# A change to a kernel

A Trainium2 kernel in raw Bass. Each change is traced through the code before it is run; then its result is given, and at the end why.

## The inputs

From the reference program:

~~~python
D_MODEL = 1024
BATCH = 1
SEQ = 512
DEPTH = 1
GRID_W = 64
CTX_LEN = 256
EPS = 1e-6
NA_HEADS = 8
HEAD_DIM = 64
NA_WIDTH = NA_HEADS * HEAD_DIM
NA_ROWS = 8
NA_COLS = 16
ROPE_THETA = 10000.0
SSD_HEADS = 8
SSD_HEAD_DIM = 64
SSD_WIDTH = SSD_HEADS * SSD_HEAD_DIM
SSD_GROUPS = 2
SSD_STATE = 128
SSD_CONV = 3
SSD_CHUNK = 128
GN = SSD_GROUPS * SSD_STATE
XBC_WIDTH = SSD_WIDTH + 2 * GN
MIX_WIDTH = NA_WIDTH + SSD_WIDTH
IN_WIDTH = 3 * NA_WIDTH + SSD_WIDTH + XBC_WIDTH + 2 * SSD_HEADS
D_FF = 2816
FFN_CONV = 3
DEPTH_2 = 2
N_META = 16
ATT_BLOCK = 128
ATT_HEADS = 16
ATT_HEAD_DIM = 64
DN_HEADS = 8
DN_HEAD_DIM = 128
DN_CONV = 4
DN_CHUNK = 64
FFN_DIM = 2816
N_ATTN_LAYERS = (DEPTH_2 + 1) // 2
N_DN_LAYERS = DEPTH_2 // 2
ATT_HD = ATT_HEADS * ATT_HEAD_DIM
DN_HD = DN_HEADS * DN_HEAD_DIM
ATT_IN = 4 * ATT_HD + ATT_HEADS
DN_IN = 4 * DN_HD + 2 * DN_HEADS
NEG = -1e30
_drawn_inputs = setup_inputs
def setup_inputs(seed=0):
    out = dict(first_inputs(seed))
    for name, value in second_inputs(seed + 1).items():
        if name != "x":
            out[name + "_2"] = value
    return out
def setup_inputs(seed=0):
    import zlib
    import numpy as np
    out = dict(_drawn_inputs(seed))
    spreads = {}
    factors = {'rpb': 3.511, 'ssd_conv_b': 7.49, 'ssd_d': 4.266, 'ffn_conv_b': 8.0}
    for name, (base, spread) in spreads.items():
        noise = np.random.default_rng([zlib.crc32(name.encode()), seed]).standard_normal(out[name].shape)
        drawn = base * np.exp(spread * noise) if base else spread * noise
        out[name] = __import__('jax').numpy.asarray(drawn.astype(out[name].dtype))
    for name, factor in factors.items():
        out[name] = (out[name] * factor).astype(out[name].dtype)
    return out
~~~

## The kernel

This version passes the check below. Parts that the changes do not touch are left out, as marked.

~~~python
from contextlib import ExitStack
import numpy as np
import concourse.bass as bass
from concourse import mybir
F = mybir.dt.float32
R = mybir.dt.float32r
ALU = mybir.AluOpType
ACT = mybir.ActivationFunctionType
AX = mybir.AxisListType
D = 1024
KD = D // 128
S = 512
CT = 256
NM = 16
L = S + NM
EPS = 1e-6
# ... lines 17 to 20 left out
HALF = [(0, L // 2), (L // 2, L // 2)]
# ... lines 22 to 24 left out
LEVELS = [1, 2, 4, 8, 16, 32, 64]
COLS = [
# ... lines 27 to 32 left out
    ("b_forget", 16), ("q_norm", 1), ("k_norm", 1),
    ("dnc0", 24), ("dnc1", 24), ("dnc2", 24), ("dnc3", 24),
    ("dn_a_log", 8), ("dn_dt_bias", 8), ("dn_o_norm", 1),
    ("f0c0", 2 * NF), ("f0c1", 2 * NF), ("f0c2", 2 * NF),
    ("f1c0", 2 * NF), ("f1c1", 2 * NF), ("f1c2", 2 * NF),
]
COL = {}
NCOL = 0
# ... lines 41 to 48 stand in the diff
    CSTAT[_n] = NCST
    NCST += _w
class Queue:
    def __init__(self, sem):
        self.sem, self.n, self.ops = sem, 0, []
# ... lines 54 to 63 left out
    def play(self, eng):
# ... lines 65 to 73 left out
        for fn, deps, sem, by in self.ops:
# ... lines 75 to 79 left out
            if sem is not None:
                ins.then_inc(sem, by)
class Bank:
    def __init__(self, t):
        self.t, self.free = t, ()
def program(nc, io, stop=None):
    ctx = ExitStack()
    with ctx:
        nsem = [0]
        def sem():
            nsem[0] += 1
            return ctx.enter_context(nc.semaphore(f"s{nsem[0]}"))
        def landing():
            return [sem(), 0]
        def sbt(stack, name, shape, dt=F):
            return stack.enter_context(nc.sbuf_tensor("t_" + name, shape, dt))
        PE, AC, DV, PO, SP = (Queue(sem()) for _ in range(5))
        def now():
            return [(q.sem, q.n) for q in (PE, AC, DV, PO)]
        banks = [Bank(ctx.enter_context(nc.psum_tensor(f"ps{i}", [128, 512], F))) for i in range(8)]
        ring = [0]
        def take():
            for _ in range(8):
                b = banks[ring[0] % 8]
                ring[0] += 1
                if b.free is not None:
                    break
            assert b.free is not None, "every bank still has to be read"
            wait, b.free = b.free, None
            return b, wait
        def mm(out, lhsT, rhs, start, stop_, *deps, sig=False):
            return PE(lambda e: e.matmul(out, lhsT, rhs, start=start, stop=stop_), *deps, sig=sig)
        def tr(out, src, ident, *deps, sig=False):
            return PE(lambda e: e.transpose(out, src, ident), *deps, sig=sig)
        def act(out, src, fn, *deps, **kw):
            return AC(lambda e: e.activation(out, src, fn, **kw), *deps)
# ... lines 116 to 121 left out
        def stt(q, out, a, s, b, op0, op1, *deps):
            return q(lambda e: e.scalar_tensor_tensor(out=out, in0=a, scalar=s, in1=b, op0=op0, op1=op1), *deps)
# ... lines 124 to 127 left out
        def recip(out, src, *deps):
            return DV(lambda e: e.reciprocal(out, src), *deps)
        def negmax(out, src, *deps):
            return DV(lambda e: e.tensor_reduce(out, src, AX.X, ALU.max, negate=True), *deps)
        def running(out, one, src, *deps):
            return DV(lambda e: e.tensor_tensor_scan(out, one, src, 0.0, MUL, ADD), *deps)
        MUL, ADD, SUB = ALU.mult, ALU.add, ALU.subtract
        xT = sbt(ctx, "xT", [128, KD, L])
        cst = sbt(ctx, "cst", [128, NCST])
        vec = sbt(ctx, "vec", [128, NCOL])
        mod = sbt(ctx, "mod", [128, 48, 2])
# ... lines 139 to 146 stand in the diff
        rstd = sbt(ctx, "rstd", [128, S + CT + 4])
        sqb = [sbt(ctx, f"sqb{i}", [128, S + CT + 4]) for i in range(2)]
        def C(name, p=128, w=128):
            return cst[0:p, CSTAT[name]:CSTAT[name] + w]
        def col(name, i=0, n=1):
            a = COL[name][0] + i
            return vec[:, a:a + n]
        cst_in = SP.dma(cst[:, :], io["cst"], landing())
        vec_in = SP.dma(vec[:, :], io["vec"], landing())
        eps_in = fill(DV, eps[:, :], EPS)
        SETUP = [cst_in, vec_in, eps_in]
        panels = []
        def cols_of(w, starts, k0=0, kc=KD, kind="split"):
            panels.extend((kind, w, k0, kc, c) for c in starts)
        def chunks(c0, n):
            return range(c0, c0 + n, 128)
        def ffn_of(w_up, w_down):
# ... lines 164 to 174 stand in the diff
        cols_of(io["attn_in"], [D * j + 128 * p for p in range(8) for j in range(4)])
        cols_of(io["attn_out"], chunks(0, D))
        ffn_of(io["up2a"], io["down2a"])
        cols_of(io["dn_in"], [4112 - 128])
        for g in range(2):
            cols_of(io["dn_in"], [D * j + 512 * g + 128 * e for e in range(4) for j in range(3)])
        cols_of(io["dn_in"], chunks(3 * D, D))
# ... lines 182 to 192 left out
        def load(i):
            while at["dma"] <= min(i, len(panels) - 1):
                j = at["dma"]
                s = j % NRAW
                _, w, k0, kc, c0 = panels[j]
# ... lines 198 to 213 left out
        def modulate_next():
            j = at["split"]
            load(j)
            at["split"] += 1
            r = j % NRAW
            x = raw[r]
            t = tt(PO, x[:, :, :], x[:, :, :], cs[:, :, 0].unsqueeze(2).broadcast_to([128, KD, 128]), MUL, raw_in[j],
                   cs_ready)
# ... lines 222 to 228 stand in the diff
            def finish():
                b, wait = take()
                p = part_free[i] = mm(b.t[:, 0:1], part[i][:, :], C("ones", 128, 1), True, True, t, wait, sig=True)
                b.free = mod_tok[m] = ts(DV, mod[:, m, 0:1], b.t[:, 0:1], col("ada_b", m), None, ADD, None, p, vec_in)
            return finish
        def split(i):
            while at["nsplit"] <= i and at["split"] < len(panels) and panels[at["split"]][0] != "paced":
# ... lines 236 to 240 left out
        def put_off(step):
            later.append((at["use"], step))
        def flush(before=len(panels)):
            while later and later[0][0] < before:
                later.pop(0)[1]()
        behind = []
# ... lines 247 to 259 left out
        def gemm(n_chunks, kc, act_h, act_l, spans, consume, ready, keep=1, every=0):
            for m in range(n_chunks):
                i = at["use"]
                split(i + 1)
                s, (high, low) = split_at[i]
                sp = spans(m)
                bs = [take() for _ in sp]
                todo = []
                for ks in (range(kc // 2), range(kc // 2, kc)):
                    todo += [(k, wh, a, high) for k in ks for a in (act_h, act_l)]
                    todo += [(k, wl, act_h, low) for k in ks]
                for n, (k, w, a, wtok) in enumerate(todo):
                    for (b, wait), (t0, tn) in zip(bs, sp):
                        last = mm(b.t[:, 0:tn], w[s][:, k, :], a[:, k, t0:t0 + tn], n == 0, n == len(todo) - 1,
                                  wait if n == 0 else None, wtok, of(ready, k), sig=(n == len(todo) - 1))
# ... lines 275 to 310 stand in the diff
                sums.square(a, of(deps, c))()
            return sums.root(scale, dst, [of(deps, c) for c in range(len(src))], now())
        def halves(h, l, src, bias, *deps, q=None):
            q = q or DV
            if bias is None:
                a = act(h, src, ACT.Copy, *deps)
                return [a, tt(q, l, src, h.bitcast(F), SUB, a, *deps)]
# ... lines 318 to 329 left out
        def last16(name, hh_, hl_, spans, tiles, ready, stack, deps):
            n = sum(tn for _, tn in spans)
            x = sbt(stack, name, [128, n])
            done = []
# ... lines 334 to 340 left out
            for i, t0 in enumerate(tiles):
                t = tr(b.t[:, 32 * i:32 * i + 32], x[96:128, t0:t0 + 128], cst[96:128, at_id:at_id + 32], done, wait,
                       sig=(i == len(tiles) - 1))
            return b, b.t[:, 0:32 * len(tiles)].rearrange("p (c h) -> p c h", h=32)[:, :, 16:32], t
        def softplus(out, x, tmp, *deps):
# ... lines 346 to 350 left out
            t2 = act(c, a, ACT.Ln, t)
# ... lines 352 to 360 left out
        def to_features(dst, src, rows, deps, n=512):
            toks = []
            for c0 in range(0, KD, 4):
                b, wait = take()
                for j in range(4):
                    t = tr(b.t[:, j * rows:(j + 1) * rows], src[0:rows, (c0 + j) * 128:(c0 + j + 1) * 128],
                           C("ident", rows, rows), wait, deps, sig=(j == 3))
# ... lines 368 to 372 left out
        s1 = ExitStack()
# ... lines 374 to 380 left out
        hh = sbt(sa, "hh", [128, KD, S + CT], R)
        hl = sbt(sa, "hl", [128, KD, S + CT], R)
# ... lines 383 to 402 left out
        for i, (_, n, dst, t0) in enumerate(comes):
# ... lines 404 to 408 left out
        def modulation(m, w, wtok):
            b, wait = take()
            for k in range(KD):
                t = mm(b.t[:, 0:2], w[:, k, :], cs[:, k, :], k == 0, k == KD - 1, wtok, cs_ready, wait,
# ... lines 413 to 417 left out
        sums = Squares(S, KD), Squares(CT, KD)
# ... lines 419 to 445 left out
        h_ready = {c: [h_x[c], h_c[c]] for c in range(KD)}
# ... lines 447 to 452 left out
        both = [(0, S), (S, CT)]
# ... lines 454 to 460 left out
        def roped(dst, b, tok):
# ... lines 462 to 465 left out
            def rest():
                b2, wait = take()
                t = mm(b2.t[:, :], C("rope"), qs[i], True, True, a, wait, cst_in, sig=True)
# ... lines 469 to 491 left out
        b, bv, tok = last16("wdt", hh, hl, both, [128 * i for i in range(6)], h_ready, sc, after_v)
# ... lines 493 to 496 left out
        b.free = t
# ... lines 498 to 504 left out
        for i, t0 in enumerate(V_AT):
            b, wait = take()
            for m in range(4):
                t = tr(b.t[:, 128 * m:128 * m + 128], vT[:, m, t0:t0 + 128], C("ident"), wait, v_tok, sig=(m == 3))
# ... lines 509 to 511 left out
        bias = sbt(sc, "nab", [128, 4, 256])
        NSC = 3
# ... lines 514 to 531 left out
        def na_scores(i):
# ... lines 533 to 542 left out
            mm(b.t[:, 0:256], q, kT[p0:p0 + 64, h // 2, 8 * KS[j]:8 * KS[j] + 256], True, True, wait, qk_ready)
# ... lines 544 to 553 left out
        def na_turn(i):
# ... lines 555 to 557 left out
            for k in range(4):
                t = tr(b.t[:, 128 * k:128 * k + 128], s[:, 128 * k:128 * k + 128], C("ident"), wait, st[i],
# ... lines 560 to 616 left out
        hh = sbt(sa, "mh", [128, KD, S], R)
        hl = sbt(sa, "ml", [128, KD, S], R)
        mix_ready = {}
        for j in range(4):
            b, wait = take()
            for m in range(4):
                t = tr(b.t[:, 128 * m:128 * m + 128], otm[:, j, 128 * m:128 * m + 128], C("ident"), wait, na_done,
# ... lines 624 to 632 left out
        sb_ = ExitStack()
# ... lines 634 to 645 left out
        Cs = [sbt(sb_, f"Cs{i}", [128, 512]) for i in range(4)]
# ... lines 647 to 649 left out
        TOK = [128 * i for i in range(4)] + [S + 1, S + 129]
# ... lines 651 to 654 left out
        b, wait = take()
        bv = b.t[:, 0:96].rearrange("p (c h) -> p c h", h=16)
        mm(bv[:, :, 0:8], C("upper"), dA[:, :, 0:8], True, True, t, wait)
        t = mm(bv[:, :, 8:16], C("lower"), dA[:, :, 8:16], True, True, sig=True)
        cum_tok = copy(DV, cumc[:, :, :], bv, t, na_end)
        b.free = cum_tok
        b2, wait = take()
        bv2 = b2.t[:, 0:96].rearrange("p (c h) -> p c h", h=16)
        t = mm(bv2, C("ones"), dA[:, :, :], True, True, wait, dA_tok, sig=True)
        t1 = tt(DV, wend[:, :, :], bv2, cumc[:, :, :], SUB, t, cum_tok, na_end)
        cd = act(cdec[:, :, :], bv2, ACT.Exp, t, t1, na_end)
        b2.free = cd
# ... lines 667 to 669 left out
        for c in range(6):
            b, wait = take()
            b2, wait2 = take()
            for m in range(4):
                t = tr(b.t[:, 128 * m:128 * m + 128], xbc[:, m, TOK[c]:TOK[c] + 128], C("ident"), wait, xbc_tok[0],
                       sig=(m == 3))
            b.free = act(xtm[:, c, :], b.t[:, :], ACT.Copy, t, na_end)
            for m in range(2):
                t = tr(b2.t[:, 128 * m:128 * m + 128], xbc[:, 4 + m, TOK[c]:TOK[c] + 128], C("ident"), wait2, xbc_tok,
# ... lines 679 to 689 left out
        def state(d, c, first):
# ... lines 691 to 695 left out
            for g in range(2):
                t2 = mm(b.t[:, 256 * g:256 * g + 256], Btm[:, c, 128 * g:128 * g + 128],
# ... lines 698 to 718 left out
        seg_free, cs_free = [na_end, na_end], [na_end] * 4
        ph = {}
        tri = ["upper", "lower"]
        def y_prep(u):
            c, g = divmod(u, 2)
            i = c % 2
            if g == 0:
                toks = []
                for d in range(2):
                    toks.append(tt(PO, heads(x1[i][:, d, :]), heads(xtm[:, c, :]),
                                   over(dts[:, c, 8 * d:8 * d + 8], 64), MUL, xt_tok[c], x1_free[i], dt_tok))
                ph["x1", c] = toks
            b, wait = take()
            t = mm(b.t[:, 0:128], xbc[:, 4 + g, TOK[c]:TOK[c] + 128], xbc[:, 6 + g, TOK[c]:TOK[c] + 128], True, True,
                   wait, xbc_tok, sig=True)
            toks = []
# ... lines 735 to 740 stand in the diff
                for e in range(4):
                    hd = 8 * d + 4 * g + e
                    t = mm(b.t[:, 128 * e:128 * e + 128], dA[:, c, hd:hd + 1].to_broadcast([128, 128]), C(tri[d]),
                           True, True, wait, dA_tok, sig=(e == 3))
                s = []
                for e in range(4):
# ... lines 747 to 756 stand in the diff
                ct = tt(PO, h4(Cs[x][:, :]), h4(Cs[x][:, :]),
                        xbc[:, 6 + g, TOK[c]:TOK[c] + 128].unsqueeze(1).broadcast_to([128, 4, 128]), MUL, t1)
                ph["m", u, d] = [mt, ct]
            cb_free[u % 2] = [ph["m", u, 0], ph["m", u, 1]]
        def y_out(u):
# ... lines 762 to 776 left out
            for j in range(2):
                m = 2 * g + j
                dst = zs[:, m, 128 * c:128 * c + 128]
                t1 = stt(DV, yt[j][:, :], xbc[:, m, TOK[c]:TOK[c] + 128], col("ssd_d", m), b.t[:, 128 * j:128 * j + 128],
# ... lines 781 to 785 left out
        for _ in states():
# ... lines 787 to 812 left out
        sums = Squares(S, KD)
# ... lines 814 to 820 left out
        hh = sbt(sa, "fhh", [128, KD, S], R)
        hl = sbt(sa, "fhl", [128, KD, S], R)
        f_ready = normed(xl, S, lambda c: gain1[:, 2, c:c + 1], lambda c: mod[:, SH2 + c, 0:1],
                         lambda c: hh[:, c, 0:S], lambda c: hl[:, c, 0:S], x_tok, r, [gt, scan_end, (PE.sem, PE.n)])
        sb_ = ExitStack()
# ... lines 826 to 866 left out
        def both(m):
            return HALF
        def forgetting(hh, hl, h_ready, oh, ol, begin):
# ... lines 870 to 882 left out
            def gates():
                b, wait = take()
                b2, wait2 = take()
                for n, (t0, tn) in enumerate(TILES):
                    o = b2.t[0:16, 0:NM] if n == 0 else b.t[0:16, 128 * (n - 1):128 * n]
                    t2 = tr(o, lf[0:tn, n, :], C("ident", tn, tn), t, wait, wait2, sig=True)
                b2.free = act(cT[:, 0:NM], b2.t[0:16, 0:NM], ACT.Copy, t2, begin)
                b.free = act(cT[:, NM:L], b.t[0:16, 0:512], ACT.Copy, t2, begin)
                t3 = fill(DV, one[:, :], 1.0, begin)
                return running(cT[:, :], one[:, :], cT[:, :], t3, b.free, b2.free)
            c_tok = gates()
            sc.close()
            aq, ak, aog = ([sbt(sb_, f"{x}{i}", [128, L]) for i in range(2)] for x in ("aq", "ak", "aog"))
# ... lines 896 to 901 stand in the diff
            pts = [sbt(sb_, f"apt{i}", [128, 640]) for i in range(NPT)]
            otm = [sbt(sb_, f"aot{i}", [128, 5, 128]) for i in range(2)]
            rs = sbt(sb_, "ars", [128, 80])
            mx = sbt(sb_, "amx", [128, 80])
            start = [begin, c_tok]
            pair_free = [start, start]
            tq_free, tv_free = [start, start], [start]
            ready, q_cp = {}, {}
            def take_pair(p):
                s = p % 2
                def consume(m, bs, tok):
                    if m < 2:
                        sq = []
                        for (ap, t0, tn), b in zip(pair_view(bs), bs):
                            a1 = act((aq, ak)[m][s][:, t0:t0 + tn], ap, ACT.Copy, tok, pair_free[s])
                            b.free = act(tq[m][:, t0:t0 + tn], ap, ACT.Square, tok, tq_free[m])
# ... lines 918 to 924 stand in the diff
                            b.free = act(tv[:, t0:t0 + tn], ap, ACT.Copy, tok, tv_free[0])
                            cp.append(b.free)
                        put_off(lambda: values(cp))
                    else:
                        toks = []
                        for (ap, t0, tn), b in zip(pair_view(bs), bs):
# ... lines 931 to 956 stand in the diff
                    for n, (t0, tn) in enumerate(TILES):
                        o = b2.t[0:tn, 0:128] if n == 0 else b.t[:, 128 * (n - 1):128 * n]
                        t = tr(o, tv[:, t0:t0 + tn], C("ident"), wait, wait2, cp, sig=True)
                    tv_free[0] = t
                    b2.free = act(V[s][0:NM, 0, :], b2.t[0:NM, 0:128], ACT.Copy, t, pair_free[s])
                    b.free = act(V[s][:, 1:5, :], b.t[:, :].rearrange("p (n f) -> p n f", n=4), ACT.Copy, t,
# ... lines 963 to 968 left out
            def gate_of(h):
                toks = []
# ... lines 971 to 977 left out
            def scores(i):
# ... lines 979 to 983 left out
                nk = t0 + tn
                s = sco[i % NSC]
                cuts = [(0, nk)] if nk <= 512 else [(0, 272), (272, nk - 272)]
                t1 = []
# ... lines 988 to 994 stand in the diff
                if n == 4:
                    negc_free[h % 2] = t1
                t2 = tt(DV, s[0:tn, t0:nk], s[0:tn, t0:nk], C("causal", tn, tn), ADD, t1)
                t3 = negmax(mx[0:tn, i:i + 1], s[0:tn, 0:nk], t1, t2, start)
                st[i] = act(s[0:tn, 0:nk], s[0:tn, 0:nk], ACT.Exp, t3, bias=mx[0:tn, i:i + 1],
                            accum_out=rs[0:tn, i:i + 1])
            def turn(i):
# ... lines 1002 to 1005 left out
                toks = [t5]
                b2, wait2 = take()
                t = tr(b2.t[0:NM, 0:qn], s[0:qn, 0:NM], C("ident", qn, qn), wait2, st[i], sig=True)
                if n:
                    b, wait = take()
                    for k in range(1, n + 1):
                        t = tr(b.t[:, 128 * (k - 1):128 * k], s[0:qn, TILES[k][0]:TILES[k][0] + 128],
                               C("ident"), wait, sig=(k == n))
# ... lines 1014 to 1018 left out
            def weigh(i):
# ... lines 1020 to 1024 left out
                for k in range(n + 1):
                    kn = TILES[k][1]
                    t = mm(b.t[0:qn, 0:64], p[0:kn, 128 * k:128 * k + qn], V[pr % 2][0:kn, k, f0:f0 + 64],
                           k == 0, k == n, wait, st[i], ready[pr, "v"], sig=(k == n))
# ... lines 1029 to 1032 left out
            def gated(pr):
                o, g = otm[pr % 2], aog[pr % 2]
                b, wait = take()
                b2, wait2 = take()
                t = tr(b2.t[:, 0:NM], o[0:NM, 0, :], C("ident", NM, NM), wait, wait2, o_parts[pr])
                for n in range(1, 5):
                    t = tr(b.t[:, 128 * (n - 1):128 * n], o[:, n, :], C("ident"), sig=(n == 4))
                otm_free[pr % 2] = t
                t1 = tt(DV, g[:, 0:NM], g[:, 0:NM], b2.t[:, 0:NM], MUL, t, ready[pr, "og"])
                t2 = tt(DV, g[:, NM:L], g[:, NM:L], b.t[:, :], MUL, t, ready[pr, "og"])
                b2.free, b.free = t1, t2
                mixed[pr] = halves(oh[:, pr, :], ol[:, pr, :], g[:, :], None, t1, t2, begin, q=PO)
                pair_free[pr % 2] = [t, mixed[pr]]
# ... lines 1046 to 1052 stand in the diff
                        ns += 1
                        if ns % 5 == 1:
                            scores(ns)
                            ns += 1
                        went = 1
# ... lines 1058 to 1071 left out
                        went = 1
                        yield 1
                    if not went:
                        yield 0
            behind.append(attend())
# ... lines 1077 to 1086 stand in the diff
        def deltanet(kT, vT, acc, r):
            begin = now()
            sb_ = ExitStack()
            qT = sbt(sb_, "dq", [128, 8, L])
            ogT = sbt(sb_, "dog", [128, 8, L])
# ... lines 1092 to 1100 left out
            cq = [rstd, sbt(sb_, "dcq", [128, L])]
            sh = ExitStack()
            hh = sbt(sh, "hh1", [128, KD, L], R)
            hl = sbt(sh, "hl1", [128, KD, L], R)
            h_ready = normed(xa, L, lambda c: col("mix_pre1", c), None, lambda c: hh[:, c, :],
# ... lines 1106 to 1116 left out
            t2 = act(small[:, 32:40], col("dn_a_log", 0, 8), ACT.Exp, vec_in)
# ... lines 1118 to 1122 left out
            b2, wait2 = take()
            mm(b.t[0:NM, 0:8], C("upper", NM, NM), gl[0:NM, 0, :], True, True, gl_tok, wait, wait2)
# ... lines 1125 to 1129 left out
            t1 = copy(DV, gcum[0:NM, 0, :], b.t[0:NM, 0:8], t, z0)
            t2 = copy(DV, gcum[:, 1:5, :], v58(b.t[:, 8:40]), t, z0)
# ... lines 1132 to 1141 left out
            cq_free = [list(h_ready.values()), begin]
            qkv_tok, og_tok, conv_tok = {}, {}, {}
            npad = [0]
            def take_qkv(g):
                def consume(m, bs, tok):
                    e, j = divmod(m, 3)
                    h = 4 * g + e
                    i = npad[0] % 2
                    npad[0] += 1
                    w = 8 * j + h
                    u, y = pad[i], (qT, kT, vT)[j][:, h, :]
                    cp = []
                    for (ap, t0, tn), b in zip(pair_view(bs), bs):
                        b.free = act(u[:, 3 + t0:3 + t0 + tn], ap, ACT.Copy, tok, pad_free[i], zt)
                        cp.append(b.free)
                    t = ts(DV, y, u[:, 0:L], col("dnc0", w), None, MUL, None, cp, begin)
                    for x in range(1, 4):
                        t = stt(DV, y, u[:, x:x + L], col(f"dnc{x}", w), y, MUL, ADD, t)
                    pad_free[i] = conv_tok[j] = t
                    if j < 2:
                        return
# ... lines 1163 to 1187 stand in the diff
                for (ap, t0, tn), b in zip(pair_view(bs), bs):
                    b.free = act(ogT[:, m, t0:t0 + tn], ap, ACT.Copy, tok, begin)
                    cp.append(b.free)
                if m % 4 == 3:
                    y = ogT[:, m - 3:m + 1, :]
                    og_tok[m // 4] = act(y, y, ACT.Silu, cp)
            S_tok, wfree, nstate = [None, None], [begin, begin], [0, 0]
            o_tok = {}
            def unit(G, n, s):
# ... lines 1197 to 1200 left out
                h4 = slice(4 * G, 4 * G + 4)
                qkv = [qkv_tok[h] for h in hs]
                B = lambda k: w[k][0:tn, :].rearrange("p (e n) -> p e n", e=4)[:, :, 0:tn]
                full = lambda k: w[k][0:tn, :].rearrange("p (e d) -> p e d", e=4)
# ... lines 1205 to 1218 left out
                ex = w["Rr"][:, :].rearrange("p (e n) -> p e n", e=4)[:, :, 0:tn]
                t1 = act(B("Y"), B("Y"), ACT.Exp, sg)
# ... lines 1221 to 1224 left out
                b2, wait2 = take()
                for e, h in enumerate(hs):
                    t = mm(P4(b)[:, e, :], kT[:, h, sl], kT[:, h, sl], True, True, wait, qkv, sig=(e == 3))
                for e, h in enumerate(hs):
                    tq = mm(P4(b2)[:, e, :], kT[:, h, sl], qT[:, h, sl], True, True, wait2, sig=(e == 3))
# ... lines 1230 to 1238 left out
                b2, wait2 = take()
                for e, h in enumerate(hs):
                    t = tr(KT4(b)[:, e, :], kT[:, h, sl], C("ident"), wait, sig=(e == 3))
                for e, h in enumerate(hs):
                    tv = tr(KT4(b2)[:, e, :], vT[:, h, sl], C("ident"), wait2, sig=(e == 3))
# ... lines 1244 to 1251 left out
                for e in range(4):
                    ty = tr(P4(b)[:, e, :], B("As")[:, e, :], C("ident", tn, tn), a1, wait, sig=(e == 3))
# ... lines 1254 to 1257 left out
                for x in lv[1:]:
# ... lines 1259 to 1266 left out
                    for e in range(4):
                        ty = mm(halves4(b)[:, e], B("As")[:, e, :], cut(B("T"), e, 0), True, True, a1, T_t, wait,
# ... lines 1269 to 1273 left out
                    last = x == lv[-1]
                    z1 = None
                    if not last:
                        b, wait = take()
                        for e in range(4):
                            z1 = mm(halves4(b)[:, e], B("TT")[:, e, :], cut(B("Y"), e, 0), True, True, yt, TT_t, wait,
                                    sig=(e == 3))
                    b2, wait2 = take()
                    for e in range(4):
                        z2 = mm(halves4(b2)[:, e], B("Y")[:, e, :], cut(B("TT"), e, 1), True, True, yt, TT_t, wait2,
# ... lines 1284 to 1288 left out
                    first = lev[0:tn, 128 * len(LEVELS) + x:128 * len(LEVELS) + x + 1]
# ... lines 1290 to 1295 left out
                if n:
                    b, wait = take()
                    for e, h in enumerate(hs):
                        t = mm(KT4(b)[:, e, :], kT[:, h, sl], Sd[G][:, 128 * e:128 * e + 128], True, True, wait,
                               S_tok[G], sig=(e == 3))
                    t1 = tt(DV, full("Y"), KT4(b), over4(geg[0:tn, n, h4]), MUL, t, y_free, g_ready)
# ... lines 1302 to 1305 left out
                for e in range(4):
                    t = mm(KT4(b)[:, e, :], B("TT")[:, e, :], full("Rr")[:, e, :], True, True, TT_t, rv, wait,
# ... lines 1308 to 1312 left out
                b2, wait2 = take()
                for e in range(4):
                    t3 = mm(b2.t[:, 128 * e:128 * e + 128], full("kd")[:, e, :], full("T")[:, e, :], True, True, kd,
                            u_t, wait2, sig=(e == 3))
                for e, h in enumerate(hs):
                    t = mm(F4(b)[:, e, :], full("T")[:, e, :], B("QK")[:, e, :], True, n == 0, u_t, qk, wait,
# ... lines 1319 to 1332 left out
                nstate[G] += 1
                yield 1
            def worker(s):
                for G in range(2):
                    for n in range(s, 5, 2):
# ... lines 1338 to 1349 stand in the diff
            oh = sbt(sh, "oh1", [128, KD, L], R)
            ol = sbt(sh, "ol1", [128, KD, L], R)
            h_read = (PE.sem, PE.n)
            mixed, acc_tok = {}, {}
            def finish(G):
# ... lines 1355 to 1446 left out
        if stop != 1:
            x_tok = {c: [x_tok[c], x_ready] for c in range(KD)}
            sums = sums_of(xa, x_tok)
            for layer in range(2):
# ... lines 1451 to 1468 left out
                else:
# ... lines 1470 to 1473 left out
                    hh = sbt(s1, "fhh1", [128, KD, L], R)
                    hl = sbt(s1, "fhl1", [128, KD, L], R)
# ... lines 1476 to 1479 left out
                h_ready = normed(xa, L, lambda c: col(f"ffn_pre{layer}", c), None, lambda c: hh[:, c, :],
# ... lines 1481 to 1492 left out
        for i in range(4):
            toks = []
# ... lines 1495 to 1506 left out
        def _(eng):
# ... lines 1508 to 1511 left out
        def _(eng):
            PE.play(eng)
        @block.scalar
        def _(eng):
            AC.play(eng)
        @block.vector
        def _(eng):
            DV.play(eng)
        @block.gpsimd
        def _(eng):
            PO.play(eng)
def constants():
    p = np.arange(128)
    f32 = np.float32
    ident = np.eye(128, dtype=f32)
# ... lines 1527 to 1533 stand in the diff
            rope[m + 32, m] = -1.0
# ... lines 1535 to 1541 stand in the diff
    lev = np.concatenate([lev, first], axis=1)
    freqs = f32(10000.0) ** (-np.arange(16, dtype=f32) / f32(16))
    t = np.arange(S)
    ang = np.concatenate([(t // 64).astype(f32)[:, None] * freqs, (t % 64).astype(f32)[:, None] * freqs], axis=1)
    ang = ang.T[p % 32].astype(f32)
    table = np.stack([np.cos(ang), np.sin(ang)]).astype(f32)
    mask = np.zeros((128, 4, 256), f32)
# ... lines 1549 to 1555 left out
def layout(inputs):
# ... lines 1557 to 1561 left out
    parts = {
# ... lines 1563 to 1568 left out
        "q_norm": np.tile(a["attn_q_norm_2"][0], 2)[:, None], "k_norm": np.tile(a["attn_k_norm_2"][0], 2)[:, None],
# ... lines 1570 to 1586 left out
    rpb = np.stack([np.stack([pad[:, 15 - w:63 - w, 7 - r:15 - r] for r in range(8)], axis=1) for w in range(16)],
                   axis=1).reshape(8, 128, 384)
# ... lines 1589 to 1599 left out
def kernel(**inputs):
# ... lines 1601 to 1603 left out
    arrays, io = {}, {}
    for name, a in layout(inputs).items():
        arrays[f"in_{name}"] = a
        io[name] = nc.dram_tensor(f"in_{name}", a.shape, mybir.dt.from_np(a.dtype), kind="ExternalInput").ap()
    io["out"] = nc.dram_tensor("out_0", (1, S, D), F, kind="ExternalOutput").ap()
# ... lines 1609 to 1611 left out
~~~

## The check

Each version is built for the chip and then run in the instruction-level simulator with its race detector on. The run must end, and the outputs must be finite and agree with the reference within bounds. A version can fail by a data race, a semaphore race, a deadlock, NaN or inf, wrong values, a read of memory that it has not written, or a refusal by the build. The simulator fills memory that was never written with NaN and refuses most reads of bytes that still belong to an earlier tile.

## Change 1, to the kernel above

~~~diff
--- before.py
+++ after.py
@@ -41,8 +41,8 @@
 for _n, _w in COLS:
     COL[_n] = (NCOL, _w)
     NCOL += _w
-CST = [("ident", 128), ("upper", 128), ("lower", 128), ("ones", 128), ("block64", 128), ("rope", 128),
-       ("causal", 128)]
+CST = [("ident", 128), ("upper", 128), ("lower", 128), ("ones", 128), ("rope", 128),
+       ("causal", 128), ("block2", 2), ("pick", 256)]
 CSTAT = {}
 NCST = 0
 for _n, _w in CST:
@@ -139,8 +139,9 @@
         gain1 = sbt(ctx, "gain1", [128, 3, KD])
         small = sbt(ctx, "small", [128, 48])
         eps = sbt(ctx, "eps", [128, 1])
-        part = [sbt(ctx, f"part{i}", [128, 128]) for i in range(4)]
-        part_free = [None] * 4
+        part = [sbt(ctx, f"part{i}", [128, 128]) for i in range(3)]
+        part_free = [None] * 3
+        roots = [sbt(ctx, f"roots{i}", [128, 20]) for i in range(4)]
         raw = [sbt(ctx, f"raw{i}", [128, KD, 128]) for i in range(NRAW)]
         wh = [sbt(ctx, f"wh{i}", [128, KD, 128], R) for i in range(NSPLIT)]
         wl = [sbt(ctx, f"wl{i}", [128, KD, 128], R) for i in range(NSPLIT)]
@@ -164,11 +165,11 @@
             for g0, gn in GROUPS:
                 cols_of(w_up, [c for m in range(g0, g0 + gn) for c in (128 * m, FF + 128 * m)])
                 cols_of(w_down, chunks(0, D), g0, gn)
-        cols_of(io["w_in"], [*chunks(0, 1536), 3088 - 128])
-        for i, c in enumerate([*chunks(2048, 1024), *chunks(1536, 512)]):
+        w_in_at = [*chunks(0, 1536), 3088 - 128, *chunks(2048, 1024), *chunks(1536, 512)]
+        for i, c in enumerate(w_in_at):
             cols_of(io["w_in"], [c])
             cols_of(io["ada_w"], [2048 + 128 * i], kind="mod")
-        cols_of(io["ada_w"], chunks(2048 + 128 * 12, 4096 - 128 * 12), kind="paced")
+        cols_of(io["ada_w"], chunks(2048 + 128 * len(w_in_at), 4096 - 128 * len(w_in_at)), kind="paced")
         cols_of(io["w_out"], chunks(0, D))
         ffn_of(io["up1"], io["down1"])
         cols_of(io["attn_in"], [4112 - 128])
@@ -222,7 +223,7 @@
             t = tt(PO, x[:, 0:4, :], x[:, 0:4, :], x[:, 4:8, :], ADD, t)
             t = tt(PO, x[:, 0:2, :], x[:, 0:2, :], x[:, 2:4, :], ADD, t)
             m = 16 + at["nmod"]
-            i = m % 4
+            i = m % 3
             t = raw_free[r] = tt(PO, part[i][:, :], x[:, 0, :], x[:, 1, :], ADD, t, part_free[i])
             at["nmod"] += 1
             load(j + NRAW)
@@ -275,36 +276,68 @@
                     if every and n % every == every - 1 and n < len(todo) - 1:
                         tick()
                 split_free[s] = last
+                flush(i - keep)
                 split(i + 2)
-                flush(i - keep)
                 consume(m, [b for b, _ in bs], last)
                 at["use"] += 1
         sq_free = [None, None]
         nsq = [0]
+        nroot = [0]
+        root_free = [None] * 4
+        def tiles_of(n):
+            return [(t, min(128, n - t)) for t in range(0, n, 128)]
+        def sums_by_token(out, sq, ones, *deps):
+            for j, (t0, tn) in enumerate(tiles_of(sq.shape[1])):
+                t = mm(out(j)[0:tn], sq[:, t0:t0 + tn], ones, True, True, *deps, sig=True)
+            return t
+        def inverse_roots(src, n, w, scale, *deps, parts=1):
+            i = nroot[0] % 4
+            nroot[0] += 1
+            x, full, part = roots[i], w * (n // 128), n % 128
+            cuts = [(128, 0, full)] + ([(part, full, full + w)] if part else [])
+            read = []
+            if parts > 1:
+                for p, a, z in cuts:
+                    y = src[0:p, a * parts:z * parts].rearrange("p (j c) -> p j c", c=parts)
+                    read.append(DV(lambda e, o=x[0:p, a:z], y=y: e.tensor_reduce(o, y, AX.X, ADD), deps, root_free[i]))
+                src = x
+            done = [act(x[0:p, a:z], src[0:p, a:z], ACT.Sqrt, deps, eps_in, read, root_free[i], scale=scale,
+                        bias=eps[0:p, 0:1]) for p, a, z in cuts]
+            return i, [recip(x[0:p, a:z], x[0:p, a:z], done) for p, a, z in cuts], read or done
+        def spread(i, n, deps):
+            out = []
+            tiles = list(enumerate(tiles_of(n)))
+            for some in ([tiles] if n <= 512 else [tiles[:2], tiles[2:]]):
+                b, wait = take()
+                at0 = some[0][1][0]
+                for j, (t0, tn) in some:
+                    t = mm(b.t[:, t0 - at0:t0 - at0 + tn], roots[i][0:tn, j:j + 1].to_broadcast([tn, 128]),
+                           C("ident", tn, tn), True, True, deps, wait, sig=True)
+                root_free[i] = t
+                out.append((b, at0, some[-1][1][0] + some[-1][1][1] - at0, t))
+            return out
         class Squares:
             def __init__(self, n, chunks):
-                step = L // 2 if n == L else 512
                 self.n, self.chunks, self.c = n, chunks, 0
-                self.spans = [(t, min(step, n - t)) for t in range(0, n, step)]
-                self.banks = [take() for _ in self.spans]
+                self.bank, self.wait = take()
             def square(self, a, *deps):
                 i = nsq[0] % 2
                 nsq[0] += 1
                 q = act(sqb[i][:, 0:self.n], a, ACT.Square, deps, sq_free[i])
                 return lambda: self.add(i, q)
             def add(self, i, q):
-                for (b, wait), (t0, tn) in zip(self.banks, self.spans):
-                    self.tok = mm(b.t[:, 0:tn], C("ones"), sqb[i][:, t0:t0 + tn], self.c == 0,
-                                  self.c == self.chunks - 1, q, wait if self.c == 0 else None, sig=True)
+                at0, by = self.c, self.chunks
+                self.tok = sums_by_token(lambda j: self.bank.t[:, by * j + at0:by * j + at0 + 1], sqb[i][:, 0:self.n],
+                                         C("ones", 128, 1), q, self.wait)
                 sq_free[i] = self.tok
                 self.c += 1
             def root(self, scale, dst, *deps):
+                i, r, self.bank.free = inverse_roots(self.bank.t, self.n, 1, scale, self.tok, parts=self.chunks)
                 done = []
-                for (b, _), (t0, tn) in zip(self.banks, self.spans):
-                    b.free = act(dst[:, t0:t0 + tn], b.t[:, 0:tn], ACT.Sqrt, self.tok, deps, scale=scale,
-                                 bias=eps[:, 0:1])
+                for b, t0, tn, t in spread(i, self.n, r):
+                    b.free = act(dst[:, t0:t0 + tn], b.t[:, 0:tn], ACT.Copy, t, deps)
                     done.append(b.free)
-                return recip(dst[:, 0:self.n], dst[:, 0:self.n], done)
+                return done
         def rstd_of(src, n, deps, scale, dst):
             sums = Squares(n, len(src))
             for c, a in enumerate(src):
@@ -735,6 +768,8 @@
             for d in range(2):
                 toks.append(tt(DV, CBm[u % 2][:, d, :], b.t[:, 0:128], C(tri[d]), MUL, t, cb_free[u % 2]))
             b.free = toks
+            h4 = lambda a: a.rearrange("p (e n) -> p e n", e=4)
+            ex = []
             for d in range(2):
                 x = 2 * (u % 2) + d
                 b, wait = take()
@@ -747,10 +782,11 @@
                     hd = 8 * d + 4 * g + e
                     s.append(ts(DV, seg[d][:, 128 * e:128 * e + 128], b.t[:, 128 * e:128 * e + 128],
                                 cumc[:, c, hd:hd + 1], 0.0, SUB, ALU.min, t, cum_tok, seg_free[d]))
-                t1 = act(Cs[x][:, :], b.t[:, :], ACT.Exp, t, s, cs_free[x])
-                b.free = t1
                 t2 = act(seg[d][:, :], seg[d][:, :], ACT.Exp, s)
-                h4 = lambda a: a.rearrange("p (e n) -> p e n", e=4)
+                b.free = t1 = act(Cs[x][:, :], b.t[:, :], ACT.Exp, t, s, cs_free[x])
+                ex.append((t1, t2))
+            for d, (t1, t2) in enumerate(ex):
+                x = 2 * (u % 2) + d
                 mt = tt(DV, h4(Ms[x][:, :]), h4(seg[d][:, :]),
                         CBm[u % 2][:, d, :].unsqueeze(1).broadcast_to([128, 4, 128]), MUL, t2, toks, m_free[x])
                 seg_free[d] = mt
@@ -896,6 +932,8 @@
             V = [sbt(sb_, f"av{i}", [128, 5, 128]) for i in range(2)]
             tq = [sbt(sb_, f"atq{i}", [128, L]) for i in range(2)]
             tv = sbt(sb_, "atv", [128, L])
+            rT = sbt(sb_, "arT", [4, L])
+            rT_free = [begin]
             NSC, NPT = 5, 3
             negc = [sbt(sb_, f"anc{i}", [128, L]) for i in range(2)]
             sco = [sbt(sb_, f"asc{i}", [128, L]) for i in range(NSC)]
@@ -918,7 +956,7 @@
                             sq += [a1, b.free]
                         q_cp[m] = sq
                         if m == 1:
-                            put_off(norms)
+                            put_off(sums)
                     elif m == 2:
                         cp = []
                         for (ap, t0, tn), b in zip(pair_view(bs), bs):
@@ -931,26 +969,34 @@
                             b.free = act(aog[s][:, t0:t0 + tn], ap, ACT.Sigmoid, tok, pair_free[s])
                             toks.append(b.free)
                         ready[p, "og"] = toks
-                def norms():
-                    done = [[], []]
-                    sums = []
+                def sums():
+                    b, wait = take()
                     for j in range(2):
+                        t = tq_free[j] = sums_by_token(lambda x: b.t[:, 4 * x + 2 * j:4 * x + 2 * j + 2], tq[j],
+                                                       C("block2", 128, 2), wait, q_cp[j])
+                    i, r, b.free = inverse_roots(b.t, L, 4, 1.0 / 64, t)
+                    put_off(lambda: turned(i, r, q_cp[0], q_cp[1]))
+                def turned(i, r, *cp):
+                    b, wait = take()
+                    b2, wait2 = take()
+                    for x, (t0, tn) in enumerate(tiles_of(L)):
+                        o = b.t[0:4, t0:t0 + tn] if x < 4 else b2.t[0:4, 0:tn]
+                        t = tr(o, roots[i][0:tn, 4 * x:4 * x + 4], C("ident", tn, tn), r, wait, wait2, sig=True)
+                    root_free[i] = t
+                    b.free = act(rT[:, 0:512], b.t[0:4, :], ACT.Copy, t, rT_free[0])
+                    b2.free = act(rT[:, 512:L], b2.t[0:4, 0:L - 512], ACT.Copy, t, rT_free[0])
+                    put_off(lambda: norms(cp, b.free, b2.free))
+                def norms(cp, *there):
+                    toks = []
+                    for j, dst in enumerate((aq[s], ak[s])):
                         for t0, tn in HALF:
                             b, wait = take()
-                            t = mm(b.t[:, 0:tn], C("block64"), tq[j][:, t0:t0 + tn], True, True, wait, q_cp[j],
-                                   sig=True)
-                            sums.append((j, b, t0, tn, t))
-                    for j, b, t0, tn, t in sums:
-                        b.free = act(tq[j][:, t0:t0 + tn], b.t[:, 0:tn], ACT.Sqrt, t, scale=1.0 / 64,
-                                     bias=eps[:, 0:1])
-                        done[j].append(b.free)
-                    toks = []
-                    for j, dst in enumerate((aq[s], ak[s])):
-                        t = recip(tq[j][:, :], tq[j][:, :], done[j])
-                        tq_free[j] = stt(DV, dst[:, :], dst[:, :], col(("q_norm", "k_norm")[j]), tq[j][:, :], MUL,
-                                         MUL, t, q_cp[j])
-                        toks.append(tq_free[j])
-                    ready[p, "qk"] = toks
+                            rT_free[0] = t = mm(b.t[:, 0:tn], C("pick", 4, 256)[:, 128 * j:128 * j + 128],
+                                                rT[:, t0:t0 + tn], True, True, there, wait, sig=True)
+                            d = dst[:, t0:t0 + tn]
+                            b.free = stt(DV, d, d, col(("q_norm", "k_norm")[j]), b.t[:, 0:tn], MUL, MUL, t, cp[j])
+                            toks.append(b.free)
+                    ready[p] = [toks, ready[p, "v"]]
                 def values(cp):
                     b, wait = take()
                     b2, wait2 = take()
@@ -988,7 +1034,7 @@
                 for a, w in cuts:
                     b, wait = take()
                     t = mm(b.t[0:tn, 0:w], aq[p % 2][p0:p0 + 64, t0:t0 + tn], ak[p % 2][p0:p0 + 64, a:a + w],
-                           True, True, wait, ready[p, "qk"], sig=True)
+                           True, True, wait, ready[p], sig=True)
                     b.free = stt(DV, s[0:tn, a:a + w], b.t[0:tn, 0:w], 0.125, negc[h % 2][0:tn, a:a + w],
                                  MUL, ADD, t, negc_tok[h], sco_free[i % NSC])
                     t1.append(b.free)
@@ -1046,7 +1092,7 @@
             def attend():
                 ns = nt = nw = ng = 0
                 while ng < 8:
-                    go = ns < 80 and (ns // 10, "v") in ready
+                    go = ns < 80 and ns // 10 in ready
                     went = 0
                     if go and ns - nt < NSC - 1:
                         scores(ns)
@@ -1077,10 +1123,10 @@
             for p in range(8):
                 while p > 1 and p - 2 not in mixed:
                     tick()
-                gemm(4, KD, hh, hl, both, take_pair(p), h_ready, every=2 if p else 0)
-                flush()
+                gemm(4, KD, hh, hl, both, take_pair(p), h_ready, keep=0, every=2 if p else 0)
                 if p == 0:
                     gate_of(0)
+            flush()
             drain()
             sb_.close()
             return mixed
@@ -1163,25 +1209,26 @@
                     act3 = [act(d[:, h, :], d[:, h, :], ACT.Silu, conv_tok[x]) for x, d in enumerate((qT, kT, vT))]
                     sq = [act(cq[x][:, 0:L], d[:, h, :], ACT.Square, act3[x], cq_free[x])
                           for x, d in enumerate((qT, kT))]
-                    put_off(lambda: norms(h, act3, sq))
+                    put_off(lambda: put_off(lambda: sums(h, act3, sq)))
                 return consume
-            def norms(h, act3, sq):
-                sums = []
+            def sums(h, act3, sq):
+                b, wait = take()
                 for x in range(2):
-                    for t0, tn in HALF:
-                        b, wait = take()
-                        t = mm(b.t[:, 0:tn], C("ones"), cq[x][:, t0:t0 + tn], True, True, wait, sq[x], sig=True)
-                        sums.append((x, b, t0, tn, t))
-                done = [[], []]
-                for x, b, t0, tn, t in sums:
-                    b.free = act(cq[x][:, t0:t0 + tn], b.t[:, 0:tn], ACT.Sqrt, t, scale=1.0, bias=eps[:, 0:1])
-                    done[x].append(b.free)
+                    cq_free[x] = t = sums_by_token(lambda j: b.t[:, 5 * x + j:5 * x + j + 1], cq[x][:, 0:L],
+                                                   C("ones", 128, 1), wait, sq[x])
+                done = []
+                for x in range(2):
+                    i, r, b.free = inverse_roots(b.t[:, 5 * x:5 * x + 5], L, 1, 1.0, t)
+                    done.append((i, r))
+                put_off(lambda: norms(h, act3, done))
+            def norms(h, act3, done):
                 toks = [act3[2]]
                 for x, d in enumerate((qT, kT)):
-                    t = recip(cq[x][:, 0:L], cq[x][:, 0:L], done[x])
-                    cq_free[x] = stt(DV, d[:, h, :], d[:, h, :], (128 ** -0.5, 1.0)[x], cq[x][:, 0:L], MUL, MUL, t,
-                                     act3[x])
-                    toks.append(cq_free[x])
+                    i, r = done[x]
+                    for b, t0, tn, t in spread(i, L, r):
+                        y = d[:, h, t0:t0 + tn]
+                        b.free = stt(DV, y, y, (128 ** -0.5, 1.0)[x], b.t[:, 0:tn], MUL, MUL, t, act3[x])
+                        toks.append(b.free)
                 qkv_tok[h] = toks
             def take_og(m, bs, tok):
                 cp = []
@@ -1338,12 +1385,11 @@
                         while 4 * G + 3 not in qkv_tok:
                             yield 0
                         yield from unit(G, n, s)
-            gemm(12, KD, hh, hl, both, take_qkv(0), h_ready)
+            gemm(12, KD, hh, hl, both, take_qkv(0), h_ready, keep=0)
+            behind.extend([worker(0), worker(1)])
+            gemm(12, KD, hh, hl, both, take_qkv(1), h_ready, keep=0, every=3)
+            gemm(8, KD, hh, hl, both, take_og, h_ready, keep=0, every=3)
             flush()
-            behind.extend([worker(0), worker(1)])
-            gemm(12, KD, hh, hl, both, take_qkv(1), h_ready, every=3)
-            flush()
-            gemm(8, KD, hh, hl, both, take_og, h_ready, every=3)
             sh.close()
             for i in range(2):
                 sq_free[i] = pad_free[i]
@@ -1527,7 +1573,10 @@
     upper = (p[:, None] <= p[None, :]).astype(f32)
     lower = (p[:, None] >= p[None, :]).astype(f32)
     ones = np.ones((128, 128), f32)
-    block64 = (p[:, None] // 64 == p[None, :] // 64).astype(f32)
+    block2 = (p[:, None] // 64 == np.arange(2)[None, :]).astype(f32)
+    pick = np.zeros((128, 2, 128), f32)
+    for r in range(4):
+        pick[r, r // 2, 64 * (r % 2):64 * (r % 2) + 64] = 1.0
     rope = np.zeros((128, 128), f32)
     for m in range(128):
         if m % 64 < 32:
@@ -1535,7 +1584,7 @@
         else:
             rope[m - 32, m] = 1.0
     causal = np.where(p[None, :] <= p[:, None], 0.0, NEG).astype(f32)
-    cst = np.concatenate([ident, upper, lower, ones, block64, rope, causal], axis=1)
+    cst = np.concatenate([ident, upper, lower, ones, rope, causal, block2, pick.reshape(128, 256)], axis=1)
     lev = np.stack([((p[None, :] // (2 * s) == p[:, None] // (2 * s)) & (p[None, :] % (2 * s) >= s)
                      & (p[:, None] % (2 * s) < s)).astype(f32) for s in LEVELS], axis=1).reshape(128, -1)
     first = np.stack([np.where(p % (2 * s) < s, -1.0, 0.0) for s in LEVELS], axis=1).astype(f32)
~~~

### Trace

1. Hunks in order.
- CST drops `block64` and adds `block2` (2 columns) and `pick` (256).
- `part` goes from 4 to 3 buffers, and `roots`, 4 × [128,20], is new.
- The w_in panel order interleaves a "mod" panel after each of 25 weight panels. The paced range follows, and `i = m % 3`.
- `gemm` flushes before `split(i + 2)`.
- New helpers `sums_by_token`, `inverse_roots` and `spread` appear. `Squares` holds one bank, and `root` returns a list.
- `y_prep` is split into two loops over d.
- Attention adds `rT` [4,L]. `norms` becomes `sums`, `turned`, `norms`, and the key `ready[p]` replaces `ready[p,"qk"]`.
- The delta net's norms become a three-step chain, with `keep=0` and moved flushes.
- `constants` builds the new tables.

2. Constants. CST order is ident, upper, lower, ones, rope, causal, block2, pick, and the concatenation has the same order. Widths 6·128+2+256 = 1026 match. Printed uses of `block64` are all removed; left-out lines cannot be checked.

3. Panels. `w_in_at` has 12+1+8+4 = 25 entries, so 25 mod panels. The paced range starts at 2048+3200 and covers 896 columns, 7 panels. 25+7 = 32, the same columns in the same order, and `m = 16 + at["nmod"]` still names them. The weight order is unchanged. The pacing loop is left out, so whether it assumes a count is not visible.

4. Can three `part` buffers be overwritten before `finish` records `part_free[i]`? The body of `split` is left out; suppose finish is put off with the current use number.
- Step 0: `split(1)` and `split(2)` meet mods 0 and 1, both use 0.
- Step 1: `flush(0)` runs nothing, and `split(3)` meets mod 2. Three are outstanding, in parts 0, 1, 2.
- Step 2: `flush(1)` finishes mods 0 and 1 before `split(4)` meets mod 3, part 0.
- Middle step i: `flush(i-1)` leaves one outstanding and split adds one.
- The `wdt` panel through `last16` can add one.

The moved flush is what makes three enough. `cs_ready` must be bound before the first split; those lines are left out.

5. Squares arithmetic. `sums_by_token` multiplies lhsT `sq[:, t0:t0+tn]` (K=128, M=tn) by ones [128,1], giving [tn,1] at column 8j+c. For n=528, j runs 0..4 and columns 0..39 are used. The last tile writes only partitions 0..15. `inverse_roots` reads [0:128, 0:32] as (4,8) and [0:16, 32:40] as (1,8), so it reads exactly what was written. Each matmul is its own group with start=True, and by the Trainium skill's PSUM page that clears bits but not data, so earlier columns survive. Nothing accumulates in PSUM across chunks; the vector reduction adds them. The result goes to `x[0:p, a:z]`, then Sqrt waits on `read`, then recip on `done`. The bank's free token is `read`, its only readers.

6. `spread`. lhsT is `roots[i][0:tn, j:j+1]` broadcast to 128 and rhs is ident, so out[m,n] = r[n]. With n=528 the banks cover 256 and 272 columns; with n=512 one bank covers 512. The tokens are (b, 0, 256) and (b, 256, 272), and `at0` is right. `root` copies after t and deps, so earlier readers of dst are still waited for. `root_free[i]` is set to the last PE token, and PE completes matmuls in order.

7. Can a `roots` slot be reused before its reader is recorded? Squares spreads at once. The attention chain holds one slot for one step. The delta net holds two for one step, and the next head's come three steps later. Four slots cover this.

8. `y_prep`. For each d, `s` waits t, `t2` waits s, and `t1` waits t and s. b.free = t1 therefore covers the DV reads too, and ACT and DV do not read that bank together. seg[0] and seg[1] are separate, and mt waits on its own `t2` and `toks`. Only the order changes.

9. Attention, pair 0, steps 0..3.
- m=1 puts off `sums` (use 1).
- At m=2 the flush runs it and puts off `turned` (use 2); consume puts off `values` (use 2).
- At m=3 both run, `norms` is put off (use 3), and `ready[0,"v"]` exists.
- At pair 1, m=0, `norms` runs and sets `ready[0]`, after `gate_of(0)`.
- Pair 7's norms is run by the final `flush()` before `drain()`.

At pair 2 the loop waits for `mixed[0]`, and ready[0] was set in pair 1, so it can progress.

10. Layout. The sums go to columns 4x+2j+c, 20 in all, filling `roots` exactly. The transposes give rT row 2j+c. `pick[r, r//2, 64*(r%2):...]` sends rows 2j and 2j+1 to the two head halves. The stt has one PSUM tensor input, in1, which is legal. rT is rewritten only after `rT_free[0]`, the previous pair's last matmul.

11. `put_off(lambda: norms(cp, b.free, b2.free))` reads `b.free` late. By pair p+1, m=0, the bank may have been retaken, so the value can be None or a newer token. Does the rT read then lose its wait on the ACT copies? A retaken bank's first matmul carries the old free token as `wait`, and it sits earlier on the same PE queue. The later pick matmul follows that wait, so the copies are already complete. If the bank was not retaken, the token is the copy itself. The newer token belongs to an instruction already recorded, so no cycle forms. `q_cp` is also read late, at m=3, before the next m=0 overwrites it.

12. Delta net. Head h is consumed at m=3e+2. The nested put_off costs one step, `sums` runs at +2 and `norms` at +3. The next head's Squares into `cq` are recorded at +3, after sums set `cq_free[x]`. In `sums`, b.free keeps only x=1's tokens, but ScalarE is strict FIFO and x=0's reads come earlier on it. Head 3's token appears at m=2 of the second gemm; until then workers `yield 0`, as `attend` already may. Head 7's chain ends in `take_og` at m=2, and flush precedes `sh.close()`.

13. Banks. The old delta-net norms held four beside the gemm's two; now at most two are added. Attention adds at most two. Less pressure on `take()`.

14. Space. Always: −512 + 320 + 520 = +328 bytes; attention adds 2112. The total cannot be formed from the printed lines.

15. Weighing. No printed line gives a fault. The riskiest new access is the pick matmul's read of `rT` under late-bound bank tokens, closed by the `wait` carried on the PE queue by whoever retakes the bank. What remains is the unseen pacing loop, `cs_ready` binding and the space total. The forecast is a pass.

Verdict before the run: it passes the check (chance of passing: 79 in 100).

### Result

The version passed the check.

## Why change 1 passed

A near version failed with a data race:

~~~text
RaceCondition: Single-core race (core 0)
WRITE(t_part1) without proper synchronization with prior op READ(t_part1) which is PE instruction #311, but this WRITE is only synchronized with PE instructions through #262.
Prior Instruction I-1244 :  PE Matmult wait:S[s4]>=4 out=[dt.float32@ps5_set:[[512, 128], [1, 1]]] in=[dt.float32@t_cst_set+384:[[1026, 128], [1, 1]], dt.float32@t_part1_set:[[128, 128], [1, 128]]] start_tensor_calc=True stop_tensor_calc=True tile_size=(128, 128) tile_position=(0, 0)  update:S[s1]++1
[cut]
~~~

From that version to this one (the hunks that bear on the fault; 10 others are left out):

~~~diff
--- before.py
+++ after.py
@@ -277,6 +277,6 @@
                         tick()
                 split_free[s] = last
+                flush(i - keep)
                 split(i + 2)
-                flush(i - keep)
                 consume(m, [b for b, _ in bs], last)
                 at["use"] += 1
~~~

The tightest point is `part`. `i = m % 3` reuses a buffer after three modulation panels, and the new write waits on `part_free[i]`, which only a put-off `finish` sets.

In `gemm`, `flush(i - keep)` now stands before `split(i + 2)`. With finishes put off at the current use (those lines are left out), mods 0 and 1 belong to use 0 and mod 2 to use 1. At step 2 `flush(1)` records the finish of mod 0 before `split(4)` reaches mod 3. `m = 16 + at["nmod"]` gives 16 and 19, both part 1.

The near version had the two calls the other way round. Mod 3's write then took a stale `part_free[1]`, and mod 0's ones-matmul was recorded later. The message shows a `t_part1` WRITE not ordered after matmul #311, which reads `t_part1`, and synchronized only through #262. That matmul waits for `S[s4]>=4`. The fourth semaphore belongs to the Pool queue, and `modulate_next` puts four Pool instructions on it for a panel, so the read is that of the first panel, mod 0, and the next write of part 1 is mod 3's. The gap of 49 would fit 48 gemm matmuls plus the finish, as one step of 24 entries over two spans or as two steps over one span; the spans of that gemm are left out.

The deciding rule comes from the code: a token must be recorded before the write that uses it is recorded.

On a chip. No chip run of this version is shown, and a pass in the simulator leaves that open.

The trace in hindsight. The forecast was right. Step 4 decided it: "The moved flush is what makes three enough" matches the near version's race. Its buffer numbers are false. "Three are outstanding, in parts 0, 1, 2" should be parts 1, 2, 0 for mods 0, 1, 2, and "mod 3, part 0" should be part 1, since 19 % 3 = 1. That is the buffer in the message. The use number in step 4 was a guess about left-out lines, and the pacing loop in step 3, the binding of `cs_ready` and the space total in step 14 also rested on unseen lines. The pass settles these for the build and the simulator.

To carry over. When a change shrinks a rotating buffer whose free token is set by a deferred step, count the deferred steps outstanding at each new write, and check that the flush is recorded before the write that reuses the slot.
